# Reworked tail of the trunk kernel: final normalisation done per token half, with explicit issue ordering and fewer, larger output DMAs

A Trainium2 kernel in Tile, reviewed for correctness before it was run.

## The reference

~~~python
import math
import jax, jax.numpy as jnp
from jax import lax
import numpy as np
D_MODEL = 2048
BATCH = 1
SEQ = 256
DEPTH = 2
CHUNK = 64
N_A = DEPTH // 2
N_B = DEPTH - N_A
POOL_WINDOWS = (2, 4, 8, 16)
N_POOL_GROUPS = len(POOL_WINDOWS)
POOL_GROUP_DIM = D_MODEL // N_POOL_GROUPS
HEAD_DIM = 128
N_HEADS = D_MODEL // HEAD_DIM
D_FF = 4 * D_MODEL
Q_BLOCK = 128
EPS = 1e-6
kernel_name = "yoco_pool_stickbreaking_trunk"
def rms_norm(x, g):
    xf = x.astype(jnp.float32)
    y = xf * lax.rsqrt(jnp.mean(xf * xf, axis=-1, keepdims=True) + EPS)
    return (y * g.astype(jnp.float32)).astype(x.dtype)
def multiscale_pool_mixer(x, w_pool, scale):
    B, S, D = x.shape
    xg = x.reshape(B, S, N_POOL_GROUPS, POOL_GROUP_DIM)
    pos = jnp.arange(S)
    outs = []
    for g, w in enumerate(POOL_WINDOWS):
        xf = xg[:, :, g, :].astype(jnp.float32)
        cs = jnp.cumsum(xf, axis=1)
        lag = jnp.pad(cs, ((0, 0), (w, 0), (0, 0)))[:, :S]
        cnt = jnp.minimum(pos + 1, w).astype(jnp.float32)[None, :, None]
        diff = ((cs - lag) / cnt - xf).astype(x.dtype)
        outs.append(jnp.einsum('bsc,ce->bse', diff, w_pool[g]))
    return jnp.concatenate(outs, axis=-1) * scale
def squared_relu_mlp(x, w_up, w_down):
    h = jax.nn.relu(jnp.einsum('bsd,df->bsf', x, w_up))
    return jnp.einsum('bsf,fd->bsd', h * h, w_down)
def stick_breaking_attention(q, k, v):
    B, S, H, Dh = q.shape
    inv_sqrt = 1.0 / math.sqrt(Dh)
    outs = []
    for i in range(S // Q_BLOCK):
        q0 = i * Q_BLOCK
        end = q0 + Q_BLOCK
        qb = q[:, q0:end]
        kb = k[:, :end]
        vb = v[:, :end]
        z = jnp.einsum('bthd,bshd->bhts', qb, kb).astype(jnp.float32) * inv_sqrt
        t_idx = q0 + jnp.arange(Q_BLOCK)
        s_idx = jnp.arange(end)
        causal = s_idx[None, :] < t_idx[:, None]
        log_beta = jax.nn.log_sigmoid(z)
        log_1m = jnp.where(causal, jax.nn.log_sigmoid(-z), 0.0)
        between = lax.cumsum(log_1m, axis=3, reverse=True) - log_1m
        a = jnp.where(causal, jnp.exp(log_beta + between), 0.0)
        outs.append(jnp.einsum('bhts,bshd->bthd', a.astype(vb.dtype), vb))
    return jnp.concatenate(outs, axis=1)
def setup_inputs(seed: int = 0) -> dict:
    key = jax.random.key(seed)
    ks = jax.random.split(key, 16)
    f32 = jnp.float32
    def nrm(k, shape, fan_in):
        return jax.random.normal(k, shape, f32) * (fan_in ** -0.5)
    def gain(k, shape):
        return 1.0 + 0.05 * jax.random.normal(k, shape, f32)
    x = jax.random.normal(ks[0], (BATCH, SEQ, D_MODEL), f32)
    pool_norm = gain(ks[1], (N_A, D_MODEL))
    pool_w = nrm(ks[2], (N_A, N_POOL_GROUPS, POOL_GROUP_DIM, POOL_GROUP_DIM), POOL_GROUP_DIM)
    pool_scale = 0.5 + 0.05 * jax.random.normal(ks[3], (N_A, D_MODEL), f32)
    kv_norm = gain(ks[4], (D_MODEL,))
    w_kv = nrm(ks[5], (D_MODEL, 2 * D_MODEL), D_MODEL)
    attn_norm = gain(ks[6], (N_B, D_MODEL))
    w_q = nrm(ks[7], (N_B, D_MODEL, D_MODEL), D_MODEL)
    w_o = nrm(ks[8], (N_B, D_MODEL, D_MODEL), D_MODEL)
    mlp_norm = gain(ks[9], (DEPTH, D_MODEL))
    w_up = nrm(ks[10], (DEPTH, D_MODEL, D_FF), D_MODEL)
    w_down = nrm(ks[11], (DEPTH, D_FF, D_MODEL), D_FF)
    final_norm = gain(ks[12], (D_MODEL,))
    return {"x": x, "pool_norm": pool_norm, "pool_w": pool_w, "pool_scale": pool_scale,
            "kv_norm": kv_norm, "w_kv": w_kv, "attn_norm": attn_norm, "w_q": w_q,
            "w_o": w_o, "mlp_norm": mlp_norm, "w_up": w_up, "w_down": w_down,
            "final_norm": final_norm}
def reference(x, pool_norm, pool_w, pool_scale, kv_norm, w_kv, attn_norm, w_q, w_o,
              mlp_norm, w_up, w_down, final_norm):
    B, S, D = x.shape
    k_shared = None
    v_shared = None
    for layer in range(DEPTH):
        if layer < N_A:
            x = x + multiscale_pool_mixer(rms_norm(x, pool_norm[layer]), pool_w[layer],
                                          pool_scale[layer])
        else:
            if layer == N_A:
                kv = jnp.einsum('bsd,de->bse', rms_norm(x, kv_norm), w_kv)
                kv = kv.reshape(B, S, 2, N_HEADS, HEAD_DIM)
                k_shared = kv[:, :, 0]
                v_shared = kv[:, :, 1]
            j = layer - N_A
            q = jnp.einsum('bsd,de->bse', rms_norm(x, attn_norm[j]), w_q[j])
            q = q.reshape(B, S, N_HEADS, HEAD_DIM)
            o = stick_breaking_attention(q, k_shared, v_shared).reshape(B, S, D)
            x = x + jnp.einsum('bsd,de->bse', o, w_o[j])
        x = x + squared_relu_mlp(rms_norm(x, mlp_norm[layer]), w_up[layer], w_down[layer])
    return rms_norm(x, final_norm)
_drawn_inputs = setup_inputs
def setup_inputs(seed=0):
    import zlib
    import numpy as np
    out = dict(_drawn_inputs(seed))
    spreads = {}
    factors = {'kv_norm': 2.668, 'attn_norm': 6.551}
    for name, (base, spread) in spreads.items():
        noise = np.random.default_rng([zlib.crc32(name.encode()), seed]).standard_normal(out[name].shape)
        drawn = base * np.exp(spread * noise) if base else spread * noise
        out[name] = __import__('jax').numpy.asarray(drawn.astype(out[name].dtype))
    for name, factor in factors.items():
        out[name] = (out[name] * factor).astype(out[name].dtype)
    return out
~~~

## The kernel before

This version passed the check below.

Parts that the change does not touch are left out, as marked.

~~~python
import math
from contextlib import ExitStack
from itertools import cycle
import concourse.bass as bass
import concourse.tile as tile
from concourse import mybir
from concourse._compat import with_exitstack
F32 = mybir.dt.float32
F32R = mybir.dt.float32r
BF16 = mybir.dt.bfloat16
AF = mybir.ActivationFunctionType
ALU = mybir.AluOpType
AX = mybir.AxisListType
PSUM = bass.MemoryType.PSUM
P = 128
S = 256
D = 2048
NT = S // P
NB = 512
NCH = D // NB
KT = NB // P
F = 8192
GF = 2 * NB
NG = F // GF
HD = 128
NHG = 4
EPS = 1e-6
WINDOWS = (2, 4, 8, 16)
REACH = P + max(WINDOWS)
BCOLS = REACH + P
RAW = 3
LOADS = 6
SPLITS = 3
WARM = 12
EDGE = 120
COLS = ("pool", "mlp0", "mlp1", "kv", "attn", "pool_scale", "final")
SLOT = {1: 0, 2: 1, 3: 2, 5: 3, 7: 4, 6: 5, 4: 6}
PARTS = 7
CHAIN = {4: ("c", (1, 1)), 5: ("c", (1, 0)), 6: ("c", None), 3: ("c", (0, 1)),
         1: ("d", (0, 0)), 7: ("d", (1, 0)), 2: (None, (0, 1))}
def stage_plan(g):
    if g == 0:
        order = "U000 U010 U001 U011 U100 U101 U110 U111"
    elif g < NG:
        order = ("T0 T1 P40 T2 T3 P41" if g == 1 else "T2 P40 T3 P41 T0") + " P10 "
        order += ("" if g == 1 else "T1 ") + ("P11 D00 D01 P50 P51 D10 P60 P61 D11 D20 P70 P71 D21 "
                                              "P30 P31 D30 P20 P21 D31")
        if g == NG - 1:
            order = order.replace("D11 D20 P70 P71 D21 P30 P31 D30 P20 P21 D31",
                                  "D11 P70 P71 D20 P30 P31 D21 P20 P21 D30")
    else:
        order = "T0 T1 E31 T2 T3 D00 D01 D10 D11 D20 D21 D30 D31"
    return [(s[0], *map(int, s[1:])) for s in order.split()]
@with_exitstack
def trunk_kernel(ctx: ExitStack, tc: tile.TileContext, xt_in, band, cols, pool_w, up_w, down_w,
                 k_w, q_w, v_w, o_w, out):
    nc = tc.nc
    def scope(**kw):
        return tc.tile_pool(reuse_waits="tile", **kw)
    const = ctx.enter_context(tc.tile_pool(name="const", bufs=1))
    wraw = ctx.enter_context(tc.tile_pool(name="wraw", bufs=RAW))
    chain = ctx.enter_context(tc.tile_pool(name="chain", bufs=1))
    whi = ctx.enter_context(tc.tile_pool(name="whi", bufs=3))
    wlo = ctx.enter_context(tc.tile_pool(name="wlo", bufs=3))
    xpool = ctx.enter_context(tc.tile_pool(name="xpool", bufs=1))
    small = ctx.enter_context(tc.tile_pool(name="small", bufs=1))
    edge = ctx.enter_context(tc.tile_pool(name="edge", bufs=1, side="right"))
    nc.vector.memset(edge.tile([P, EDGE], F32, name="edge"), 0.0)
    ps_w = ctx.enter_context(tc.tile_pool(name="ps_w", bufs=4, space=PSUM))
    nc.scalar.preload_act_table_set("natural_log_exp_and_others")
    gt = const.tile([P, len(COLS), D // P], F32, name="gt")
    G = {name: i for i, name in enumerate(COLS)}
    ones = const.tile([P, P], F32, name="ones")
    nc.vector.memset(ones, 1.0)
    onesr = const.tile([P, P], F32R, name="onesr")
    nc.vector.tensor_copy(onesr, ones)
    ident = const.tile([P, P], F32, name="ident")
    laterr = const.tile([P, P], F32R, name="laterr")
    with tc.tile_pool(name="setup", bufs=1, side="right") as setup, tc.high_priority(), \
            tc.tile_pool(name="ps_i", bufs=1, space=PSUM) as ps_i:
        idle = setup.tile([P, NB], BF16, name="idle")
        nc.vector.memset(idle, 0.0)
        warm = ps_i.tile([P, NB], F32, name="warm")
        for i in range(WARM):
            nc.tensor.matmul(warm, lhsT=idle[:, 0:P], rhs=idle, start=True, stop=True)
        later = setup.tile([P, P], F32, name="later")
# ... lines 87 to 93 left out
    eps = const.tile([P, 112], F32, name="eps")[:, 0:1]
    nc.vector.memset(eps, EPS)
    order, latest = [], {}
    def block(src, gain=None, tag=None, add=False, after=None):
        base = latest.get(tag) if add else None
        order.append((src, gain, tag, base, base if after is None else after))
# ... lines 100 to 123 left out
    LINKS = ("c0", "c1", "d0", "d1")
    raws, ready = {}, []
    state = {"loaded": 0, "split": 0, "used": 0}
    def wide(tag, dtype=F32):
        return chain.tile([P, KT, NB], dtype, name=tag)
    def load():
# ... lines 130 to 134 left out
        if base is None:
            raw = wide(tag) if tag else wraw.tile([P, KT, NB], F32, name="raw")
# ... lines 137 to 145 left out
    def split():
# ... lines 147 to 150 left out
        hi = whi.tile([P, KT, NB], F32R, name="hi")
        lo = wlo.tile([P, KT, NB], F32R, name="lo")
# ... lines 153 to 177 left out
    def product_w(acts, evacuate, groups=NCH):
        banks = [ps_w.tile([P, 2 * S], F32, name="bank") for _ in range(KT)]
        for kg in range(groups):
            hi, lo = next_block()
            for j in range(KT):
                cols = slice(j * P, (j + 1) * P)
                for k in range(KT):
                    first = kg == 0 and k == 0
                    last = kg == groups - 1 and k == KT - 1
                    a = acts[kg][:, k, :]
                    def whole():
                        nc.tensor.matmul(banks[j], lhsT=hi[:, k, cols], rhs=a, start=first,
                                         stop=last)
                    if first:
                        whole()
                    nc.tensor.matmul(banks[j][:, 0:S], lhsT=lo[:, k, cols], rhs=a[:, 0:S],
                                     start=False, stop=False)
                    if not first:
                        whole()
                if kg == groups - 1:
                    evacuate(j, banks[j])
            after_block()
    def summed(new_pair, then):
        pair = []
        def go(j, bank):
            if j % 2 == 0:
                pair.append(new_pair())
            s = pair[-1][:, j % 2, :]
            nc.scalar.copy(out=s, in_=bank[:, S:2 * S])
            nc.vector.tensor_tensor(out=s, in0=bank[:, 0:S], in1=s, op=ALU.add)
            if j % 2:
                then(slice(j - 1, j + 1), pair[-1])
        return go
    def by_token(banks, act, w, first, last):
        hi, lo = w
        for t in range(NT):
            for k in range(KT):
                a_hi = act[:, k, t * P:(t + 1) * P]
                a_lo = act[:, k, S + t * P:S + (t + 1) * P]
                nc.tensor.matmul(banks[t], lhsT=a_hi, rhs=hi[:, k, :], start=first and k == 0,
                                 stop=False)
                nc.tensor.matmul(banks[t], lhsT=a_lo, rhs=hi[:, k, :], start=False, stop=False)
                nc.tensor.matmul(banks[t], lhsT=a_hi, rhs=lo[:, k, :], start=False,
                                 stop=last and k == KT - 1)
    def product_a(acts, evacuate, groups=NCH):
        banks = [ps_w.tile([P, NB], F32, name="bank") for _ in range(NT)]
        for kg in range(groups):
            by_token(banks, acts[kg], next_block(), kg == 0, kg == groups - 1)
            if kg == groups - 1:
                for t in range(NT):
                    evacuate(t, banks[t])
            after_block()
    def rsqrt_mean(ss, shape, name):
        r = small.tile(shape, F32, name=name)
        nc.scalar.activation(out=r, in_=ss, func=AF.Ln, scale=1.0 / D, bias=eps)
        ms = small.tile(shape, F32, name=f"{name}_ms")
        nc.vector.tensor_scalar(out=ms, in0=ss, scalar1=1.0 / D, scalar2=EPS, op0=ALU.mult,
                                op1=ALU.add)
        nc.scalar.activation(out=r, in_=r, func=AF.Exp, scale=-0.5)
        nc.vector.scalar_tensor_tensor(out=ms, in0=ms, scalar=-0.5, in1=r, op0=ALU.mult,
                                       op1=ALU.mult)
        nc.vector.tensor_tensor(out=ms, in0=ms, in1=r, op=ALU.mult)
        nc.vector.scalar_tensor_tensor(out=r, in0=ms, scalar=1.5, in1=r, op0=ALU.add,
                                       op1=ALU.mult)
        return r
    xr = [xpool.tile([P, D], F32, name=f"xr{t}") for t in range(NT)]
    def chunk(t, n):
        return xr[t][:, n * NB:(n + 1) * NB]
    class Norm:
        def __init__(self):
            self.parts = [None] * NCH
            self.ss = small.tile([P, 32], F32, name="ss", bufs=2)[:, 0:NT * NCH].rearrange(
                "p (t n) -> p t n", t=NT)
        def squares(self, n):
            for t in range(NT):
                sq = small.tile([P, NB], F32, name="sq")
                nc.scalar.activation(out=sq, in_=chunk(t, n), func=AF.Square,
                                     accum_out=self.ss[:, t, n:n + 1])
        def take(self, n):
            self.squares(n)
            if n == NCH - 1:
                self.rows()
            self.make(n)
        def turned(self, n, half, order):
            bank = self.new_bank().rearrange("p (t k s) -> p t k s", t=NT, k=2)
            for i, t in enumerate(order):
                for k in range(2):
                    c = n * NB + (2 * half + k) * P
                    nc.tensor.transpose(bank[:, i, k, :], xr[t][:, c:c + P], ident)
            return bank
        def rows(self):
            total = small.tile([P, 48], F32, name="total")[:, 0:NT]
            nc.vector.tensor_reduce(out=total, in_=self.ss, axis=AX.X, op=ALU.add)
            self.r = rsqrt_mean(total, [P, NT], "rows")
        def diag(self, pool, t):
            d = pool.tile([P, P], F32, name=f"diag{t}")
            nc.vector.tensor_scalar(out=d, in0=ident, scalar1=self.r[:, t:t + 1], scalar2=None,
                                    op0=ALU.mult)
            return d
        def spread(self, diags, bank):
            for t in range(NT):
                nc.tensor.matmul(bank[:, t * P:(t + 1) * P], lhsT=ones, rhs=diags[t], start=t == 0,
                                 stop=t == NT - 1)
        def per_column(self, pool, bank):
            self.spread([self.diag(pool, t) for t in range(NT)], bank)
            rb = pool.tile([P, S], F32, name="rb")
            nc.scalar.copy(out=rb, in_=bank[:, 0:S])
            return rb
    class Plain(Norm):
        def __init__(self, new_bank):
            super().__init__()
            self.new_bank = new_bank
        def make(self, n):
            xt = self.parts[n] = wide(LINKS[n], F32R)
            for half in range(2):
                bank = self.turned(n, half, (0, 1)).rearrange("p t k s -> p k t s")
                ks = slice(2 * half, 2 * half + 2)
                hi = xt[:, ks, 0:S].rearrange("p k (t s) -> p k t s", t=NT)
                lo = xt[:, ks, S:2 * S].rearrange("p k (t s) -> p k t s", t=NT)
                for k in range(2):
                    nc.scalar.copy(out=hi[:, k], in_=bank[:, k])
                    nc.vector.tensor_tensor(out=lo[:, k], in0=bank[:, k],
                                            in1=hi[:, k].bitcast(F32), op=ALU.subtract)
    class Fast(Norm):
        def __init__(self, gain, new_bank, homes):
            super().__init__()
            self.gain, self.new_bank, self.pools = gain, new_bank, []
            self.f, self.homes = [None] * NCH, homes
        def release(self):
            while self.pools:
                self.pools.pop().release()
        def make(self, n, src=None):
            self.quarters(n, src)
            self.sums(n)
        def quarters(self, n, src=None):
            if n == 0:
                self.other = wide("d1", F32R).rearrange("p n (l k s) -> p n l k s", l=2, k=2)
            pool = tc.alloc_tile_pool(name=f"fast{n}", bufs=1, side="right", reuse_waits="tile")
            self.pools.append(pool)
            hi = pool.tile([P, PARTS, 2, P], F32R, name="fh")
            lo = pool.tile([P, PARTS, 2, P], F32R, name="fl")
            self.parts[n] = (hi, lo)
            f = self.f[n] = wide(self.homes[n]).rearrange("p a (b k s) -> p (a b) k s", b=2, k=2)
            for half in range(2):
                if src is None:
                    bank = self.turned(n, half, (0, 1))
                for k in range(2):
                    c = 2 * half + k
                    x = bank[:, :, k, :] if src is None else src[:, c, :].rearrange(
                        "p (t s) -> p t s", t=NT)
                    nc.scalar.activation(out=f[:, 2 * half:2 * half + 2, k, :], in_=x, func=AF.Copy,
                                         scale=gt[:, self.gain, n * KT + c:n * KT + c + 1])
            for h, l, x in ((hi[:, 0], lo[:, 0], f[:, 0]),
                            (self.other[:, n, 0], self.other[:, n, 1], f[:, 1]),
                            (hi[:, 1:3], lo[:, 1:3], f[:, 2:4])):
                nc.scalar.copy(out=h, in_=x)
                nc.vector.tensor_tensor(out=l, in0=x, in1=h.bitcast(F32), op=ALU.subtract)
        def sums(self, n):
            f, (hi, lo) = self.f[n], self.parts[n]
            for i in range(2):
# ... lines 338 to 350 left out
    def four_banks(layer):
        return tc.alloc_tile_pool(name=f"ps_s{layer}", bufs=1, space=PSUM, reuse_waits="tile")
    def bank_of(ps_s, names):
        names = cycle(names)
        return lambda: ps_s.tile([P, NB], F32, name=next(names))
    def mlp(layer, norm, following, ps_s):
        with ExitStack() as later_pools:
            new_bank = bank_of(ps_s, ("turn", "x", "y", "z"))
            pools = {}
            def new_h(name, shape, dtype=F32):
                if not pools:
                    pools["h"] = later_pools.enter_context(scope(name=f"h{layer}", bufs=1))
                return pools["h"].tile(shape, dtype, name=name)
            bank, u, h = {}, {}, {}
            r = None
            def product(i, part):
                name = {1: "x", 6: "x", 7: "x", 5: "y", 3: "y", 2: "z", 4: "z"}[i]
                begins = part == 0 and i in (1, 5, 2, 4)
                if begins:
                    bank[name] = ps_s.tile([P, NB], F32, name=name)
# ... lines 371 to 393 left out
                if i in (4, 1, 5, 6):
                    nc.scalar.copy(out=new({4: "21", 1: "11", 5: "22", 6: "12"}[i]), in_=b)
                elif i == 3:
                    nc.vector.tensor_tensor(out=u["12"], in0=b, in1=u["12"], op=ALU.add)
                    relu("12")
                elif i == 2:
                    nc.vector.tensor_tensor(out=u["11"], in0=b, in1=u["11"], op=ALU.add)
                    relu("11")
                else:
                    nc.vector.tensor_tensor(out=u["21"], in0=u["21"], in1=b, op=ALU.subtract)
                    relu("21")
                    nc.vector.scalar_tensor_tensor(out=u["22"], in0=b, scalar=-1.0, in1=u["22"],
                                                   op0=ALU.mult, op1=ALU.subtract)
                    relu("22")
            def whole(i, j, part):
                names = (("x", "y"), ("z", "turn"))[i]
                begins, ends = j == part == 0, j == part == 1
                if begins:
                    for t in range(NT):
                        bank[names[t]] = ps_s.tile([P, NB], F32, name=names[t])
                hi, lo = next_block()
                for t in range(NT):
                    b = bank[names[t]]
                    for kg in range(2):
                        fh, fl = norm.plain(j, 2 * part + kg, t)
                        for k in range(2):
                            ah, al = fh[:, k, :], fl[:, k, :]
                            wh, wl = hi[:, 2 * kg + k, :], lo[:, 2 * kg + k, :]
                            nc.tensor.matmul(b, lhsT=ah, rhs=wh, start=begins and kg == k == 0,
                                             stop=False)
                            nc.tensor.matmul(b, lhsT=al, rhs=wh, start=False, stop=False)
                            nc.tensor.matmul(b, lhsT=ah, rhs=wl, start=False,
                                             stop=ends and kg == k == 1)
                    if ends:
                        c = u[f"{i + 1}{t + 1}"] = new_h(f"c{i + 1}{t + 1}", [P, NB])
                        nc.scalar.activation(out=c, in_=b, func=AF.Relu, scale=norm.r[:, t:t + 1])
                after_block()
            def turn(i, last):
                a, ks = i // 2, slice(2 * (i % 2), 2 * (i % 2) + 2)
                if i % 2 == 0:
                    h[a] = new_h(f"ht{a}", [P, KT, 2 * S], F32R)
                b = new_bank() if last else ps_s.tile([P, NB], F32, name="turn")
                b = b.rearrange("p (k s) -> p k s", k=2)
                for k in range(2):
                    for t in range(NT):
                        c = (2 * (i % 2) + k) * P
                        nc.tensor.transpose(b[:, k, t * P:(t + 1) * P],
                                            u[f"{a + 1}{t + 1}"][:, c:c + P], ident)
                nc.scalar.activation(out=h[a][:, ks, 0:S], in_=b, func=AF.Square)
                q = new_h("q", [P, 2, S])
                nc.scalar.activation(out=q, in_=b, func=AF.Square)
                nc.vector.tensor_tensor(out=h[a][:, ks, S:2 * S], in0=q,
                                        in1=h[a][:, ks, 0:S].bitcast(F32), op=ALU.subtract)
            def down(n, part, follow=None):
                if part == 0:
                    bank["d"] = [ps_w.tile([P, NB], F32, name="bank") for _ in range(NT)]
                by_token(bank["d"], h[part], next_block(), part == 0, part == 1)
                if part == 1:
                    for t in range(NT):
                        nc.vector.tensor_tensor(out=chunk(t, n), in0=bank["d"][t],
                                                in1=chunk(t, n), op=ALU.add)
                    if follow is not None and n == NCH - 1 and layer == 0:
                        side.append([lambda: follow.take(n)])
                    elif follow is not None:
                        follow.take(n)
            for g in range(NG + 1):
                follow = None
                if g == NG:
                    norm.release()
                    follow = following(new_bank)
                for what, *at in stage_plan(g):
                    if what == "P":
                        product(*at)
                    elif what == "T":
                        turn(*at, g == NG)
                    elif what == "U":
                        whole(*at)
                    elif what == "E":
                        down(*at)
                    else:
                        down(*at, follow)
            return follow
    ps_s = four_banks(0)
    new_bank = bank_of(ps_s, ("z", "turn"))
    norm = Fast(G["mlp0"], new_bank, ("d0", "c0", "d0", "c1"))
    pools = [tc.alloc_tile_pool(name="xs23", bufs=1, reuse_waits="tile")]
    xs = [pools[0].tile([P, KT, S], F32, name=f"xs{n}") for n in range(2, NCH)]
    pp = tc.alloc_tile_pool(name="poolmix", bufs=2, reuse_waits="tile")
    bands = pp.tile([P, NCH, BCOLS], F32, name="bands", bufs=1)
    pools.append(pp)
    early = tc.alloc_tile_pool(name="xs01", bufs=1, reuse_waits="tile")
    xs = [early.tile([P, KT, S], F32, name=f"xs{n}") for n in range(2)] + xs
    squares = early.tile([P, 2, S], F32, name="squares")
    pairs = [wide("c0"), wide("c1")]
    xg = [pairs[n // 2][:, :, n % 2 * S:(n % 2 + 1) * S] for n in range(NCH)]
    w, ys = [None] * NCH, [None] * NCH
    def gained(n):
        for k in range(KT):
            c = n * KT + k
            nc.vector.tensor_scalar(out=xg[n][:, k, :], in0=xs[n][:, k, :],
                                    scalar1=gt[:, G["pool"], c:c + 1], scalar2=None, op0=ALU.mult)
    def all_squares(n):
        for h in range(0, KT, 2):
            src = xs[n][:, h:h + 2, :]
            if n == h == 0:
                nc.scalar.activation(out=squares, in_=src, func=AF.Square)
                continue
            sq = early.tile([P, 2, S], F32, name="square", bufs=3)
            nc.scalar.activation(out=sq, in_=src, func=AF.Square)
            nc.vector.tensor_tensor(out=squares, in0=squares, in1=sq, op=ALU.add)
    def scaled_bands():
        half = early.tile([P, S], F32, name="half")
        nc.vector.tensor_tensor(out=half, in0=squares[:, 0, :], in1=squares[:, 1, :],
                                op=ALU.add)
        sums = ps_s.tile([P, NT], F32, name="x")
        for t in range(NT):
            nc.tensor.matmul(sums[:, t:t + 1], lhsT=half[:, t * P:(t + 1) * P],
                             rhs=ones[:, 0:1], start=t == 0, stop=t == NT - 1)
        r = rsqrt_mean(sums, [P, NT], "rows")
        for g in range(NCH):
            for t, a, b in ((0, 0, REACH), (1, REACH, BCOLS)):
                nc.vector.tensor_scalar(out=bands[:, g, a:b], in0=bands[:, g, a:b],
                                        scalar1=r[:, t:t + 1], scalar2=None,
                                        op0=ALU.mult)
    def mapped(g):
        ys[g] = [pp.tile([P, NB], F32, name=f"y{t}") for t in range(NT)]
        def go(t, bank):
            nc.scalar.copy(out=ys[g][t], in_=bank)
        return go
    def mixed(g):
        for h in range(0, KT, 2):
            pd = new_bank().rearrange("p (k s) -> p k s", k=2)
            for k in range(2):
                cs = slice((h + k) * P, (h + k + 1) * P)
                po = pd[:, k, :]
                nc.tensor.matmul(po[:, 0:P], lhsT=ys[g][0][:, cs], rhs=bands[:, g, 0:P],
                                 start=True, stop=False)
                nc.tensor.matmul(po[:, P:S], lhsT=ys[g][1][:, cs], rhs=bands[:, g, REACH:],
                                 start=False, stop=False)
                nc.tensor.matmul(po[:, P:REACH], lhsT=ys[g][0][:, cs],
                                 rhs=bands[:, g, P:REACH], start=False, stop=True)
                c = g * KT + h + k
                nc.vector.scalar_tensor_tensor(out=xs[g][:, h + k, :], in0=po,
                                               scalar=gt[:, G["pool_scale"], c:c + 1],
                                               in1=xs[g][:, h + k, :], op0=ALU.mult,
                                               op1=ALU.add)
        norm.quarters(g, xs[g])
    def by_tokens(g):
        for t in range(NT):
            bank = new_bank()
            for k in range(KT):
                nc.tensor.transpose(bank[:, k * P:(k + 1) * P], xs[g][:, k, t * P:(t + 1) * P],
                                    ident)
            nc.scalar.copy(out=chunk(t, g), in_=bank)
        norm.squares(g)
    def load_stream(n, ks=slice(0, KT)):
        nc.sync.dma_start(xs[n][:, ks, :], xt_in[n, :, ks, :])
    def load_map(g, halves=(0, 1)):
        if w[g] is None:
            pool, name = ((whi, "hi"), (wlo, "lo"))[g % 2]
            w[g] = pool.tile([P, KT, NB], F32, name=name)
        for half in halves:
            ks = slice(2 * half, 2 * half + 2)
            nc.sync.dma_start(w[g][:, ks, :], pool_w[g, :, ks, :])
    def product(g):
        ys[g] = [pp.tile([P, NB], F32, name=f"y{t}") for t in range(NT)]
        for t in range(NT):
            bank = ps_w.tile([P, NB], F32, name="bank")
            for k in range(KT):
                nc.tensor.matmul(bank, lhsT=xg[g][:, k, t * P:(t + 1) * P], rhs=w[g][:, k, :],
                                 start=k == 0, stop=k == KT - 1)
            nc.scalar.copy(out=ys[g][t], in_=bank)
    nc.sync.dma_start(gt, cols)
    w[0] = whi.tile([P, KT, NB], F32, name="hi")
    for k in range(KT):
# ... lines 569 to 608 left out
    def new_pair():
        return ps_m[0].tile([P, 2, NB], F32, name="bank_m")
    def other_banks():
        ps_s.release()
        ps_m.append(tc.alloc_tile_pool(name="ps_m", bufs=2, space=PSUM, reuse_waits="tile"))
    side[-1].append(other_banks)
    op = tc.alloc_tile_pool(name="att_o", bufs=1, reuse_waits="tile")
    oT = [op.tile([P, KT, 2 * S], F32R, name=f"oT{hg}") for hg in range(NHG)]
# ... lines 617 to 620 left out
    def scales_of_tokens():
        rk = kvq.per_column(ap, new_pair()[:, 0, :])
        rq = ap.tile([P, S], F32, name="rq")
# ... lines 624 to 627 left out
    W = 2 * S + 2 * P
# ... lines 629 to 637 left out
    def scratch():
        return at.tile([P, W], F32, name="sp", bufs=1)
    for hg in range(NHG):
        kT = ap.tile([P, KT, S], F32, name="kT")
        qT = ap.tile([P, KT, S], F32, name="qT")
        v_hi = ap.tile([P, NB], F32R, name="v_hi")
        v_lo = ap.tile([P, NB], F32R, name="v_lo")
        v_b = ap.tile([P, NB], F32, name="v_b")
        def to_heads(dst, which):
            def go(ks, s):
                nc.vector.tensor_tensor(
                    out=dst[:, ks, :], in0=s,
# ... lines 650 to 659 left out
        def logs(i, kT=kT, qT=qT, lbs=lbs, his=his, los=los):
            def go():
# ... lines 662 to 668 left out
                lb = at.tile([P, W], F32, name="lb")
# ... lines 670 to 676 left out
                hi = at.tile([P, W], F32R, name="lhi")
                lo = at.tile([P, W], F32R, name="llo")
# ... lines 679 to 682 left out
        def weights(i, lbs=lbs, his=his, los=los):
            def go():
                u, ua, ub = two_parts(new_pair())
                for l, part in enumerate((his[i], los[i])):
                    _, la, lb = two_parts(part)
                    nc.tensor.matmul(ua, lhsT=laterr, rhs=la, start=l == 0, stop=False)
                    nc.tensor.matmul(ub, lhsT=laterr, rhs=lb, start=l == 0, stop=l == 1)
                    nc.tensor.matmul(ua[:, :, P:S], lhsT=onesr, rhs=lb, start=False,
                                     stop=l == 1)
                lb = lbs[i]
                nc.vector.tensor_tensor(out=lb, in0=u, in1=lb, op=ALU.add)
                nc.scalar.activation(out=lb, in_=lb, func=AF.Exp)
                earlier_keys_only(lb)
                h = slice(0, 2 * S)
                nc.scalar.copy(out=his[i][:, h], in_=lb[:, h])
                nc.vector.tensor_tensor(out=los[i][:, h], in0=lb[:, h],
                                        in1=his[i][:, h].bitcast(F32), op=ALU.subtract)
            return go
        def mix(i, hg=hg, lbs=lbs, his=his, los=los, v_hi=v_hi, v_lo=v_lo, v_b=v_b):
            def go():
# ... lines 703 to 706 left out
                for h in range(2):
                    cs = slice((2 * i + h) * HD, (2 * i + h + 1) * HD)
                    for l, (v, a) in enumerate(((v_hi, a_hi), (v_hi, a_lo), (v_lo, a_hi))):
                        nc.tensor.matmul(o[:, h, :], lhsT=v[:, cs], rhs=a[:, h, :],
                                         start=h == 0 and l == 0, stop=False)
                    nc.tensor.matmul(o[:, h, P:S], lhsT=v_b[:, cs], rhs=b[:, h, :],
                                     start=False, stop=h == 1)
                ks = slice(2 * i, 2 * i + 2)
                nc.scalar.copy(out=oT[hg][:, ks, 0:S], in_=o)
                nc.vector.tensor_tensor(out=oT[hg][:, ks, S:2 * S], in0=o,
                                        in1=oT[hg][:, ks, 0:S].bitcast(F32), op=ALU.subtract)
            return go
        product_w(kvq.parts, to_heads(kT, "k"))
        product_w(kvq.parts, to_heads(qT, "q"))
        side.extend([[logs(0)], [logs(1)], [weights(0)], [weights(1)], [mix(0)], [mix(1)]])
        product_a(kvq.parts, to_values)
    norm1 = Fast(G["mlp1"], None, ("c0", "c1", "d0", "c0"))
    last_banks = []
    def end_of_attention():
        attention.close()
        ps_m[0].release()
        last_banks.append(four_banks(1))
        norm1.new_bank = bank_of(last_banks[0], ("z", "turn"))
    side.append([end_of_attention])
    for n in range(NCH):
        def added(t, bank, n=n):
            nc.vector.tensor_tensor(out=chunk(t, n), in0=bank, in1=chunk(t, n), op=ALU.add)
        product_a(oT, added)
        if n < NCH - 1:
            norm1.take(n)
    op.release()
    side.append([lambda: norm1.take(NCH - 1)])
    class Last(Norm):
        def __init__(self, new_bank):
            super().__init__()
            self.new_bank = new_bank
            self.pool = tc.alloc_tile_pool(name="last", bufs=1, side="right", reuse_waits="tile")
            self.y = [self.pool.tile([P, KT, S], F32, name=f"y{n}") for n in range(NCH)]
        def gain_of(self, n, c):
            return gt[:, G["final"], n * KT + c:n * KT + c + 1]
        def make(self, n):
            if n >= NCH // 2:
                return
            for half in range(2):
                bank = self.turned(n, half, (0, 1)).rearrange("p t k s -> p k t s")
                for k in range(2):
                    c = 2 * half + k
                    nc.scalar.activation(out=self.y[n][:, c, :].rearrange("p (t s) -> p t s", t=NT),
                                         in_=bank[:, k], func=AF.Copy, scale=self.gain_of(n, c))
        def take(self, n):
            super().take(n)
            if n < NCH - 1:
                return
            diags = [self.diag(self.pool, t) for t in range(NT)]
            rb = self.pool.tile([P, S], F32, name="rb")
            bank = self.new_bank()
            self.spread(diags, bank)
            nc.scalar.copy(out=rb, in_=bank[:, 0:S])
            for n in range(NCH // 2, NCH):
                for half in range(2):
                    bank = self.new_bank().rearrange("p (k s) -> p k s", k=2)
                    for k in range(2):
                        c = 2 * half + k
                        cols = slice((n * KT + c) * P, (n * KT + c + 1) * P)
                        for t in range(NT):
                            nc.tensor.matmul(bank[:, k, t * P:(t + 1) * P], lhsT=xr[t][:, cols],
                                             rhs=diags[t], start=True, stop=True)
                    for k in range(2):
                        c = 2 * half + k
                        nc.scalar.activation(out=self.y[n][:, c, :], in_=bank[:, k, :],
                                             func=AF.Copy, scale=self.gain_of(n, c))
                    ks = slice(2 * half, 2 * half + 2)
                    nc.scalar.dma_start(out[n, :, ks, :], self.y[n][:, ks, :])
            for n in range(NCH // 2):
                for half in range(2):
                    ks = slice(2 * half, 2 * half + 2)
                    nc.vector.tensor_tensor(out=self.y[n][:, ks, :], in0=self.y[n][:, ks, :],
                                            in1=rb.unsqueeze(1).to_broadcast([P, 2, S]),
                                            op=ALU.mult)
                    nc.sync.dma_start(out[n, :, ks, :], self.y[n][:, ks, :])
            self.pool.release()
    mlp(1, norm1, Last, last_banks[0])
    last_banks[0].release()
def _band():
    import numpy as np
    out = np.zeros((P, len(WINDOWS), BCOLS), np.float32)
    for g, w in enumerate(WINDOWS):
        full = np.zeros((S, S), np.float32)
        for t in range(S):
            n = min(t + 1, w)
            full[t + 1 - n:t + 1, t] = np.float32(1) / np.float32(n)
            full[t, t] -= 1
# ... lines 799 to 801 left out
def _columns(w):
    k, n = w.shape
    if n == F:
        w = w.reshape(2, 2, 2, 2, P, NG, 2, NB)
        return w.transpose(5, 6, 2, 0, 4, 1, 3, 7).reshape(NG, 2, 2, 2, P, KT, NB)
    return w.reshape(k // NB, KT, P, n // NB, NB).transpose(3, 0, 2, 1, 4)
def kernel(x, pool_norm, pool_w, pool_scale, kv_norm, w_kv, attn_norm, w_q, w_o, mlp_norm, w_up,
           w_down, final_norm):
    import numpy as np
    import concourse.bacc as bacc
    from concourse.bass_utils import run_bass_kernel_spmd
    def np32(a):
        return np.asarray(a)
    x, pool_w, w_kv, w_q, w_o, w_up, w_down = map(np32, (x, pool_w, w_kv, w_q, w_o, w_up, w_down))
    vectors = {"pool": pool_norm, "mlp0": mlp_norm[0], "mlp1": mlp_norm[1], "kv": kv_norm,
               "attn": attn_norm, "pool_scale": pool_scale, "final": final_norm}
    cols = np.stack([np32(vectors[name]).reshape(D // P, P) for name in COLS])
    arrays = {
        "xt": x.reshape(S, NCH, KT, P).transpose(1, 3, 2, 0),
        "band": _band(),
        "cols": cols.transpose(2, 0, 1),
        "pool_w": pool_w[0].reshape(NCH, KT, P, NB).transpose(0, 2, 1, 3),
        "up_w": np.stack([_columns(w) for w in w_up]),
# ... lines 825 to 831 left out
    nc = bacc.Bacc("TRN2", target_bir_lowering=False, num_devices=1)
    ins, args = {}, []
    for name, a in arrays.items():
        a = np.ascontiguousarray(a)
        ins[f"in_{name}"] = a
        args.append(nc.dram_tensor(f"in_{name}", a.shape, mybir.dt.from_np(a.dtype),
                                   kind="ExternalInput").ap())
    args.append(nc.dram_tensor("out_y", (NCH, P, KT, S), F32, kind="ExternalOutput").ap())
    with tile.TileContext(nc) as tc:
        trunk_kernel(tc, *args)
    r = run_bass_kernel_spmd(nc, [ins], core_ids=[0])
    y = r.results[0]["out_y"].reshape(NCH, P, KT, S)
    return np.ascontiguousarray(y.transpose(3, 0, 2, 1)).reshape(1, S, D)
~~~

## The change

The last RMS norm is split by token tile, so that token tile 0 can be reduced, scaled and multiplied while tile 1 is still being finished. Each tile gets its own sum, reciprocal root and diagonal. The row scales stay in PSUM, where VectorE reads them directly, and chunks 2 and 3 are scaled on TensorE through the diagonals, one bank per chunk and token tile. `tc.issue_after` keeps bulk evacuation work from getting ahead of the short critical chain on ScalarE and VectorE. The outputs leave as three whole-chunk DMAs and two half-chunk DMAs.

~~~diff
--- before.py
+++ after.py
@@ -1,6 +1,6 @@
 import math
-from contextlib import ExitStack
+from contextlib import ExitStack, nullcontext
 from itertools import cycle
 import concourse.bass as bass
 import concourse.tile as tile
 from concourse import mybir
@@ -226,35 +226,36 @@
             if kg == groups - 1:
                 for t in range(NT):
                     evacuate(t, banks[t])
             after_block()
-    def rsqrt_mean(ss, shape, name):
-        r = small.tile(shape, F32, name=name)
+    def rsqrt_mean(ss, shape, name, pool=small, after=None):
+        r = pool.tile(shape, F32, name=name)
         nc.scalar.activation(out=r, in_=ss, func=AF.Ln, scale=1.0 / D, bias=eps)
-        ms = small.tile(shape, F32, name=f"{name}_ms")
+        ms = pool.tile(shape, F32, name=f"{name}_ms")
         nc.vector.tensor_scalar(out=ms, in0=ss, scalar1=1.0 / D, scalar2=EPS, op0=ALU.mult,
                                 op1=ALU.add)
-        nc.scalar.activation(out=r, in_=r, func=AF.Exp, scale=-0.5)
-        nc.vector.scalar_tensor_tensor(out=ms, in0=ms, scalar=-0.5, in1=r, op0=ALU.mult,
-                                       op1=ALU.mult)
-        nc.vector.tensor_tensor(out=ms, in0=ms, in1=r, op=ALU.mult)
-        nc.vector.scalar_tensor_tensor(out=r, in0=ms, scalar=1.5, in1=r, op0=ALU.add,
-                                       op1=ALU.mult)
-        return r
+        exp = nc.scalar.activation(out=r, in_=r, func=AF.Exp, scale=-0.5).ins
+        with tc.issue_after(after) if after is not None else nullcontext():
+            nc.vector.scalar_tensor_tensor(out=ms, in0=ms, scalar=-0.5, in1=r, op0=ALU.mult,
+                                           op1=ALU.mult)
+            nc.vector.tensor_tensor(out=ms, in0=ms, in1=r, op=ALU.mult)
+            nc.vector.scalar_tensor_tensor(out=r, in0=ms, scalar=1.5, in1=r, op0=ALU.add,
+                                           op1=ALU.mult)
+        return r, exp
     xr = [xpool.tile([P, D], F32, name=f"xr{t}") for t in range(NT)]
     def chunk(t, n):
         return xr[t][:, n * NB:(n + 1) * NB]
     class Norm:
         def __init__(self):
             self.parts = [None] * NCH
             self.ss = small.tile([P, 32], F32, name="ss", bufs=2)[:, 0:NT * NCH].rearrange(
                 "p (t n) -> p t n", t=NT)
-        def squares(self, n):
-            for t in range(NT):
+        def squares(self, n, tokens=range(NT)):
+            for t in tokens:
                 sq = small.tile([P, NB], F32, name="sq")
                 nc.scalar.activation(out=sq, in_=chunk(t, n), func=AF.Square,
                                      accum_out=self.ss[:, t, n:n + 1])
-        def take(self, n):
+        def take(self, n, added=None):
             self.squares(n)
             if n == NCH - 1:
                 self.rows()
             self.make(n)
@@ -267,9 +268,9 @@
             return bank
         def rows(self):
             total = small.tile([P, 48], F32, name="total")[:, 0:NT]
             nc.vector.tensor_reduce(out=total, in_=self.ss, axis=AX.X, op=ALU.add)
-            self.r = rsqrt_mean(total, [P, NT], "rows")
+            self.r, _ = rsqrt_mean(total, [P, NT], "rows")
         def diag(self, pool, t):
             d = pool.tile([P, P], F32, name=f"diag{t}")
             nc.vector.tensor_scalar(out=d, in0=ident, scalar1=self.r[:, t:t + 1], scalar2=None,
                                     op0=ALU.mult)
@@ -448,15 +449,15 @@
                 if part == 0:
                     bank["d"] = [ps_w.tile([P, NB], F32, name="bank") for _ in range(NT)]
                 by_token(bank["d"], h[part], next_block(), part == 0, part == 1)
                 if part == 1:
-                    for t in range(NT):
-                        nc.vector.tensor_tensor(out=chunk(t, n), in0=bank["d"][t],
-                                                in1=chunk(t, n), op=ALU.add)
+                    added = [nc.vector.tensor_tensor(out=chunk(t, n), in0=bank["d"][t],
+                                                     in1=chunk(t, n), op=ALU.add).ins
+                             for t in range(NT)]
                     if follow is not None and n == NCH - 1 and layer == 0:
                         side.append([lambda: follow.take(n)])
                     elif follow is not None:
-                        follow.take(n)
+                        follow.take(n, added)
             for g in range(NG + 1):
                 follow = None
                 if g == NG:
                     norm.release()
@@ -508,9 +509,9 @@
         sums = ps_s.tile([P, NT], F32, name="x")
         for t in range(NT):
             nc.tensor.matmul(sums[:, t:t + 1], lhsT=half[:, t * P:(t + 1) * P],
                              rhs=ones[:, 0:1], start=t == 0, stop=t == NT - 1)
-        r = rsqrt_mean(sums, [P, NT], "rows")
+        r, _ = rsqrt_mean(sums, [P, NT], "rows")
         for g in range(NCH):
             for t, a, b in ((0, 0, REACH), (1, REACH, BCOLS)):
                 nc.vector.tensor_scalar(out=bands[:, g, a:b], in0=bands[:, g, a:b],
                                         scalar1=r[:, t:t + 1], scalar2=None,
@@ -738,11 +739,12 @@
     side.append([lambda: norm1.take(NCH - 1)])
     class Last(Norm):
         def __init__(self, new_bank):
             super().__init__()
-            self.new_bank = new_bank
+            self.new_bank, self.diags = new_bank, []
             self.pool = tc.alloc_tile_pool(name="last", bufs=1, side="right", reuse_waits="tile")
-            self.y = [self.pool.tile([P, KT, S], F32, name=f"y{n}") for n in range(NCH)]
+            self.y = [self.pool.tile([P, KT, S], F32, name=f"y{n}") for n in range(NCH - 1)]
+            self.ends = [self.pool.tile([P, 2, S], F32, name=f"end{k}") for k in range(2)]
         def gain_of(self, n, c):
             return gt[:, G["final"], n * KT + c:n * KT + c + 1]
         def make(self, n):
             if n >= NCH // 2:
@@ -752,39 +754,54 @@
                 for k in range(2):
                     c = 2 * half + k
                     nc.scalar.activation(out=self.y[n][:, c, :].rearrange("p (t s) -> p t s", t=NT),
                                          in_=bank[:, k], func=AF.Copy, scale=self.gain_of(n, c))
-        def take(self, n):
-            super().take(n)
+        def scale_of(self, t, after):
+            self.squares(NCH - 1, (t,))
+            total = self.pool.tile([P, 1], F32, name=f"total{t}")
+            nc.vector.tensor_reduce(out=total, in_=self.ss[:, t, :], axis=AX.X, op=ALU.add)
+            r, exp = rsqrt_mean(total, [P, 1], f"row{t}", self.pool, after)
+            diag = self.pool.tile([P, P], F32, name=f"diag{t}")
+            return diag, exp, nc.vector.tensor_scalar(out=diag, in0=ident, scalar1=r[:, 0:1],
+                                                      scalar2=None, op0=ALU.mult).ins
+        def take(self, n, added):
             if n < NCH - 1:
+                super().take(n)
                 return
-            diags = [self.diag(self.pool, t) for t in range(NT)]
-            rb = self.pool.tile([P, S], F32, name="rb")
-            bank = self.new_bank()
-            self.spread(diags, bank)
-            nc.scalar.copy(out=rb, in_=bank[:, 0:S])
-            for n in range(NCH // 2, NCH):
-                for half in range(2):
-                    bank = self.new_bank().rearrange("p (k s) -> p k s", k=2)
-                    for k in range(2):
-                        c = 2 * half + k
-                        cols = slice((n * KT + c) * P, (n * KT + c + 1) * P)
-                        for t in range(NT):
-                            nc.tensor.matmul(bank[:, k, t * P:(t + 1) * P], lhsT=xr[t][:, cols],
-                                             rhs=diags[t], start=True, stop=True)
-                    for k in range(2):
-                        c = 2 * half + k
-                        nc.scalar.activation(out=self.y[n][:, c, :], in_=bank[:, k, :],
-                                             func=AF.Copy, scale=self.gain_of(n, c))
-                    ks = slice(2 * half, 2 * half + 2)
-                    nc.scalar.dma_start(out[n, :, ks, :], self.y[n][:, ks, :])
-            for n in range(NCH // 2):
-                for half in range(2):
-                    ks = slice(2 * half, 2 * half + 2)
-                    nc.vector.tensor_tensor(out=self.y[n][:, ks, :], in0=self.y[n][:, ks, :],
-                                            in1=rb.unsqueeze(1).to_broadcast([P, 2, S]),
-                                            op=ALU.mult)
-                    nc.sync.dma_start(out[n, :, ks, :], self.y[n][:, ks, :])
+            rb, scaled = {}, {}
+            for t in range(NT):
+                diag, *ended = self.scale_of(t, None if t else added[1])
+                rb[t] = ps_w.tile([P, NB], F32, name="bank")
+                nc.tensor.matmul(rb[t][:, 0:P], lhsT=ones, rhs=diag, start=True, stop=True)
+                for m in range(NCH // 2, NCH):
+                    bank = scaled[m, t] = self.new_bank().rearrange("p (c s) -> p c s", c=KT)
+                    for c in range(KT):
+                        cols = slice((m * KT + c) * P, (m * KT + c + 1) * P)
+                        nc.tensor.matmul(bank[:, c, :], lhsT=xr[t][:, cols], rhs=diag,
+                                         start=True, stop=True)
+            with tc.issue_after(ended[0]), tc.issue_after(ended[1]):
+                for t in range(NT):
+                    tokens = slice(t * P, (t + 1) * P)
+                    spread = rb[t][:, 0:P].unsqueeze(1).to_broadcast([P, KT, P])
+                    for m in range(NCH // 2):
+                        y = self.y[m][:, :, tokens]
+                        nc.vector.tensor_tensor(out=y, in0=y, in1=spread, op=ALU.mult)
+                    for c in range(KT):
+                        nc.scalar.activation(out=self.y[2][:, c, tokens],
+                                             in_=scaled[2, t][:, c, :], func=AF.Copy,
+                                             scale=self.gain_of(2, c))
+                    for c in range(KT):
+                        y, bank = self.ends[c // 2][:, c % 2, tokens], scaled[3, t][:, c, :]
+                        if t and c // 2:
+                            nc.vector.tensor_scalar(out=y, in0=bank, scalar1=self.gain_of(3, c),
+                                                    scalar2=None, op0=ALU.mult)
+                        else:
+                            nc.scalar.activation(out=y, in_=bank, func=AF.Copy,
+                                                 scale=self.gain_of(3, c))
+            for m in range(NCH - 1):
+                nc.sync.dma_start(out[m], self.y[m])
+            for half, queue in enumerate((nc.scalar, nc.sync)):
+                queue.dma_start(out[NCH - 1, :, 2 * half:2 * half + 2, :], self.ends[half])
             self.pool.release()
     mlp(1, norm1, Last, last_banks[0])
     last_banks[0].release()
 def _band():
~~~

## The check

The check is the build for the chip, then a run in the instruction-level simulator with its race detector on. The run must end, and the outputs must be finite and agree with the reference within bounds. The ways it can end:

A. it passes
B. a data race: two accesses to the same memory (SBUF, PSUM or DRAM) that nothing orders, a PSUM bank conflict among them
C. a semaphore race: a wait that different increments can meet, or an increment or clear that is not ordered with a wait and can change what the wait sees
D. deadlock or hang: instructions wait on each other for ever, whether the build finds the cycle, the simulator stops, or the run times out
E. NaN or inf turns up in an output or on the way
F. wrong values: finite, but they differ from the reference by more than the check allows
G. a read of memory that was never written or still holds another tile's data, or an access out of bounds
H. the build refuses the kernel: no space, an operand or instruction that the hardware rules do not allow, or a check of the builder such as low-precision accumulation
I. the chip stops the program with an error

## The review, before the run

**PSUM slots of `ps_s` (highest risk).** `take(NCH - 1)` holds four `new_bank()` tiles at once, and the pool has four names with one buffer each.
- The cycle is `turn, x, y, z`. T0–T3 consume four, and `make(0)` and `make(1)` consume four more.
- `make(2)` returns early, and chunk 3 no longer calls `make`.
- So `scaled[2,0]`, `scaled[3,0]`, `scaled[2,1]`, `scaled[3,1]` land on turn, x, y, z: four distinct banks.
- Their previous holders are the `make` transposes, freed by ScalarE copies outside the ordered block. No slot wait leads back into the block.

**PSUM slots of `ps_w`.** `rb[0]` and `rb[1]` take two of four "bank" slots. D3's accumulators hold two, and D2's pair is freed by its adds. Neither allocation waits on a reader of `rb`.

**Ordering edges.**
- For t=0, the last three VectorE operations of `rsqrt_mean` follow `added[1]`, which depends on D31's matmuls.
- The final block follows `ended[0]` (tile 1's Exp) and `ended[1]` (tile 1's diagonal).
- Those two depend on `squares`, the reduce and `added[1]`, and on nothing in the block. Every edge points to an earlier traced instruction, so there is no cycle.
- No block instruction has a direct data dependence on its edge's target, so a NoSync edge replaces no needed wait.

**Bank sharing between ScalarE and VectorE.** In `scaled[3, 1]`, ScalarE reads c=0,1 and VectorE reads c=2,3 of one bank. By the Trainium skill's PSUM page, unsynchronised reads by two engines of one bank and quadrant collide. Tile orders same-bank accesses within a tensor. `Plain.make` already reads one bank from both engines, and that version passed. All reads also follow all four matmuls of the bank.

**Accumulation flags.** Each matmul into `bank[:, c, :]` is a complete `start=True, stop=True` group on its own columns. A later start clears bits, not data, and the old tail used the same pattern.

**Uninitialised reads.**
- `rb[t][:, 0:P]` is exactly what was written.
- All four c slices of every `scaled` bank are written.
- `ss[:, t, 0:3]` comes from earlier `take` calls, and column 3 from `self.squares(NCH - 1, (t,))` before the reduce.
- `y[0]` and `y[1]` come from `make`, `y[2]` from eight copies, and each `ends` tile from four writes. All are full before their DMA.

**Indices and values.** With a diagonal as moving operand, `out[i, s] = xr[t][s, col i] * r[s]`, the wanted transposed, scaled value. `ones` times the diagonal gives `r[s]` on every partition. The gain index `n*KT + c` and token slice `t*P` match the layout `make` writes. `ends[half]` maps to c = 2·half and 2·half+1, as the output slice expects. The Newton step and activation functions are unchanged.

**SBUF space.** The old `last` pool held 16 KiB of `y`, 1 KiB of diagonals and 1 KiB of `rb`. The new one holds 12 KiB of `y`, 4 KiB of `ends`, 1 KiB of diagonals and six tiny `[P, 1]` tiles. Even at 128 bytes each those add 768 bytes, so the pool does not grow.

**Operand rules.** The VectorE multiply has one SBUF and one PSUM input. The `tensor_scalar` from PSUM has an SBUF scalar. No two SBUF inputs start in different quadrants. DMAs touch only SBUF and DRAM, and Tile makes each wait on its writers.

**Call sites.** Both older callers shown unpack the new pair from `rsqrt_mean`. `Norm.take` accepts the extra argument, and layer 0's deferred `follow.take(n)` still fits. `Last` no longer needs `self.r`.

**Least trusted place:** the nested `tc.issue_after` contexts, together with the split reading of `scaled[3, 1]`. If only one nested context took effect, the schedule would change but not the results.

A 0.87, B 0.04, C 0.01, D 0.03, E 0.005, F 0.015, G 0.01, H 0.015, I 0.005

Forecast: A.

## The result

The version passed the check. It also gave the right result on a Trainium2 chip.

## Which parts matter

Each of these was run through the same check:

- the change without its part at lines 230 to 252 (from `def rsqrt_mean(ss, shape, name):`) of the kernel before: was refused by the build ("ValueError: too many values to unpack (expected 2) /   line 857, in kernel: trunk_kernel(tc, *args) /   line 584, in trunk_kernel: scaled_bands()")

## Why

**Slots of `ps_s`.** The tail draws four banks with `bank = scaled[m, t] = self.new_bank()...` and reads none of them until the block at the end. `new_bank` cycles over the four names `("turn", "x", "y", "z")`, so any four draws in a row are distinct banks. The shown draws before them are T0–T3 (four) and `make(0)` and `make(1)` (two each), eight in all, so the four start again at `turn`. Taking `rb` from `ps_w` keeps the count at four. Drawn from `new_bank`, it would have made six draws, and the last two would have had to wait for reads inside the block. By the dependences shown that costs overlap; whether it would still build is not run.

**Ordering edges.** `tc.issue_after` adds an edge to an instruction that already exists, so each edge points back in code order.
- Tile 0's Newton steps follow `added[1]`, which is traced before the tail and rests on the matmuls of D30 and D31 and on earlier accesses of its chunk.
- The final block follows `ended[0]` (tile 1's Exp, on ScalarE) and `ended[1]` (tile 1's diagonal, on VectorE). Both rest on the squares and the reduce; the diagonal rests on the Newton steps too, which come after the Exp. Nothing in the block feeds either.
- `row{t}`, `row{t}_ms`, `total{t}` and `diag{t}` have a name per tile, so no anchor waits for a slot that the block holds.
- The edges are NoSync. No instruction in the block reads `r` or `diag`; it reads `rb`, `scaled`, `y` and the gains in `gt`. Tile 0's Newton steps read nothing that `added[1]` writes. An edge therefore replaces no data wait that is needed.

**One bank, two readers.** For the second token tile, `if t and c // 2:` sends half of `scaled[3, 1]` to VectorE and the rest to ScalarE. The columns are disjoint but the bank is the same. By the Trainium skill's page "PSUM — Partial Sum Buffer", two engines reading one bank and quadrant at once collide. Tile orders same-bank pairs within a tensor, and the race detector accepted the result. Hand-written synchronisation by address alone would miss this.

**Accumulation bits.** Four matmuls with `start=True, stop=True` share a bank, one per `c`. Each start clears the bits of the whole bank but no data, and each group is a single matmul, so nothing is lost. With a split diagonal and the parts in the outer loop, a later start would clear the bits of an open group, and its second part would overwrite instead of add (not run).

**Sums.** `super().take(n)` is no longer called for the last chunk, so column 3 of `ss` is written only by `self.squares(NCH - 1, (t,))`, before the reduce over `self.ss[:, t, :]`. Without that line the reduce would read a column that this norm's `ss` tile never wrote (not run).

**Coverage of the outputs.** `y[2]` gets eight writes, two tiles times four `c`. `ends[c // 2][:, c % 2, tokens]` matches the slice `2 * half:2 * half + 2`. `y` now has three entries, and only indices 0 to 2 are used.

**Interface.** The one run with a part left out decides this. With the old `rsqrt_mean`, the build stopped at `scaled_bands()` with "too many values to unpack (expected 2)". The old function returned one tile, and the changed callers unpack two values. That part and the call sites must go together.

**Not settled.** That run stops before the new tail is traced. It says nothing of whether any `issue_after` edge, the choice of `ps_w` or the split of `scaled[3, 1]` matters for correctness. By reading, the edges serve issue order only. No timing is shown.

## On a chip

The page "PSUM — Partial Sum Buffer" says colliding readers can get wrong data near the edge of the overlap window even without the error being raised, and two engines read `scaled[3, 1]` here, but Tile orders the two and the race detector accepted that order. For this version the result shown also reports a right result on a Trainium2 chip; how many runs that covers is not shown.

## The review in hindsight

The forecast was right. The deciding steps were the count of bank draws ("four distinct banks") and the finding that the targets of the block's edges depend "on nothing in the block". Together with the review's count of `ps_w` slots they answer the deadlock question, which was the natural fear in a tail that holds four banks and delays every read of them.

The remark that no instruction in the block depends directly on its edge's target closed the other danger, a NoSync edge standing in for a needed wait. The line on call sites, "Both older callers shown unpack the new pair from `rsqrt_mean`", is borne out for one of the two, `scaled_bands`, by the run with that part left out, which stopped there.

The bank shared by two engines was rightly rested on Tile's same-bank ordering. The reads of one bank by both engines in `Plain.make`, which had already passed, were supporting evidence.

## What to carry to other kernels

When a helper's return value changes shape, check every caller, including those far from the code being tuned: with the old helper left in place, the build here stopped in an early caller and not in the reworked tail. When reads are put off until after several banks are filled, count the draws of each name against that name's buffers in the pool. Where two engines split the reads of one PSUM tile, ask what orders them by bank and quadrant, since the PSUM page says that disjoint columns do not prevent a collision.
